# A change to a kernel

A Trainium2 kernel in raw Bass. Each change is traced through the code before it is run; then its result is given, and at the end why.

## The inputs

From the reference program:

~~~python
D_MODEL = 1024
BATCH = 1
SEQ = 512
DEPTH = 2
CHUNK = 64
N_META = 16
PAD_FRONT = 128 - N_META
Q_BLOCK = 128
NORM_EPS = 1e-6
NEG_INF = -1e30
A_HEADS = 8
A_DIM = 64
IDX_HEADS = 8
IDX_DIM = 64
IDX_SCALE = (IDX_DIM ** -0.5) * (IDX_HEADS ** -0.5)
TOPK_MAX = 256
B_HEADS = 4
B_DK = 64
B_DV = 128
GLA_GATE_RANK = 16
GLA_TAU = 16.0
C_HEADS = 4
C_DK = 64
C_DV = 128
ROPE_BASE = 10000.0
D_HEADS = 8
D_DIM = 64
REL_BUCKETS = 32
REL_MAX_DIST = 128
SPLIT_AB = (A_HEADS * A_DIM, A_HEADS * A_DIM, A_HEADS * A_DIM, A_HEADS * A_DIM,
            IDX_HEADS * IDX_DIM, IDX_DIM, IDX_HEADS,
            B_HEADS * B_DK, B_HEADS * B_DK, B_HEADS * B_DV, B_HEADS * B_DV, GLA_GATE_RANK)
SPLIT_CD = (C_HEADS * C_DK, C_HEADS * C_DK, C_HEADS * C_DV, C_HEADS * C_DV,
            D_HEADS * D_DIM, D_HEADS * D_DIM, D_HEADS * D_DIM, D_HEADS * D_DIM)
W_AB = sum(SPLIT_AB)
W_CD = sum(SPLIT_CD)
MIX_AB = A_HEADS * A_DIM + B_HEADS * B_DV
N_EVEN = (DEPTH + 1) // 2
def setup_inputs(seed=0):
    out = dict(first_inputs(seed))
    for name, value in second_inputs(seed + 1).items():
        if name != "x":
            out[name + "_2"] = value
    return out
def setup_inputs(seed=0):
    import zlib
    import numpy as np
    out = dict(_drawn_inputs(seed))
    spreads = {}
    factors = {'rel_bias': 6.849,
     'a_q_a_norm_2': 8.0,
     'a_kv_a_norm_2': 6.006,
     'a_q_head_norm_2': 8.0,
     'a_k_head_norm_2': 8.0,
     'ffn2_norm_2': 8.0,
     'a_pool_scale_2': 7.666}
    for name, (base, spread) in spreads.items():
        noise = np.random.default_rng([zlib.crc32(name.encode()), seed]).standard_normal(out[name].shape)
        drawn = base * np.exp(spread * noise) if base else spread * noise
        out[name] = __import__('jax').numpy.asarray(drawn.astype(out[name].dtype))
    for name, factor in factors.items():
        out[name] = (out[name] * factor).astype(out[name].dtype)
    return out
~~~

## The kernel

This version passes the check below. Parts that the changes do not touch are left out, as marked.

~~~python
import itertools
import numpy as np
import concourse.bass as bass
from concourse import mybir
from contextlib import ExitStack
F32 = mybir.dt.float32
F32R = mybir.dt.float32r
BF16 = mybir.dt.bfloat16
ALU = mybir.AluOpType
ACT = mybir.ActivationFunctionType
AX = mybir.AxisListType
P = 128
D = 1024
KT = D // P
SEQ = 512
META = 16
T = SEQ + META
PAD = P - META
CH = 64
NT = SEQ // P
DFF = 2816
FT = DFF // P
BC = 256
EXP_SAFE = 30.0
EPS = 1e-6
NEG = -1e30
TAKEN = -3e38
TOPK = 128
HEADS = 8
HD = 64
LH = 4
LV = 128
IDX_SCALE = (64 ** -0.5) * (8 ** -0.5)
MQK = 96
ROPE = 32
NFFN = 4
GROUPS = ((0, 8), (8, 8), (16, 6))
def token_tile(t):
    return (0, META) if t == 0 else (META + P * (t - 1), P)
def shape_constants():
    out = {}
    p = np.arange(P)
    out["ident"] = np.eye(P)
    out["flip"] = np.eye(P)[::-1]
    rot = np.zeros((P, P))
    for m in range(P):
        if m % HD < HD // 2:
            rot[m + HD // 2, m] = -1.0
        else:
            rot[m - HD // 2, m] = 1.0
    out["rot"] = rot
    half = HD // 2
# ... lines 53 to 186 left out
BLOCKS, FIRST, UNITS = weight_plan()
# ... lines 188 to 193 left out
def program(nc, inp, const_in, buckets_in, out, bias_line):
    ctx = ExitStack()
    sems = {}
    def S(name):
        if name not in sems:
            sems[name] = ctx.enter_context(nc.semaphore(name))
        return sems[name]
    ps = ctx.enter_context(nc.psum_tensor("ps", [P, 8, 512], F32))
# ... lines 202 to 215 left out
    def const(name, c0=0, n=None, rows=P):
        pack, at_, width = CONST[name]
        return K[pack][0:rows, at_ + c0:at_ + (width if n is None else c0 + n)]
# ... lines 219 to 244 left out
    MH = at("MH", GA, [P, KT, T], F32R)
# ... lines 246 to 339 left out
    mixh = lambda m: MH[:, m, :]
    mixl = lambda m: ML[:, m, :]
    mixparts = {"gla": lambda m: (MH[:, m:m + 4, :], ML[:, m:m + 4, :]), "dsa": lambda m: (MH[:, m:m + 4, :], ML[:, m:m + 4, :]),
# ... lines 343 to 381 left out
    def split_low(pool, b):
        pool.wait_ge(S("weights_high"), b + 1)
        k, w = BLOCKS[b].kts, blk_cols(b)
        for k0 in range(0, k, 2):
            ks = slice(k0, min(k, k0 + 2))
            ins = nc.gpsimd.tensor_tensor(wl[:, b % 2, ks, 0:w], raw[:, b % 2, ks, 0:w], wh[:, b % 2, ks, 0:w].bitcast(F32), ALU.subtract)
        ins.then_inc(S("weights_low"), 1)
# ... lines 389 to 519 left out
    def norm_act(act, name, h_ready):
# ... lines 521 to 534 left out
        if n.hi is None:
# ... lines 536 to 547 left out
    def norm_dve(dve, name):
# ... lines 549 to 562 left out
        for m in range(n.n):
            g = gain[:, n.gain_at + m:n.gain_at + m + 1]
            if n.hi is not None and m >= 2:
                low(m - 2)
                dve.wait_ge(S("norm_low"), m0 + m - 1)
            dst = n.plain(m) if n.hi is None else tmp[:, m % 2, 0:n.w]
            nc.vector.scalar_tensor_tensor(out=dst, in0=n.src(m), scalar=g, in1=rstd[:, 0:n.w],
                                           op0=ALU.mult, op1=ALU.mult).then_inc(S("normed"), 1)
        if n.hi is not None:
            low(n.n - 2)
            low(n.n - 1)
    def norm_ready(pe, name):
        m0 = tiles_before[name][1]
        return lambda k: pe.wait_ge(S("norm_low"), m0 + k + 1)
    def chain_of(*gens):
        for g in gens:
            yield from g
    chain = {}
    def step(eng, ins):
        key = "dve_step" if eng is dve_e[0] else "act_step" if eng is act_e[0] else "pool_step"
        chain[key] = chain.get(key, 0) + 1
        ins.then_inc(S(key), 1)
        eng.wait_ge(S(key), chain[key])
    dve_e, act_e = [None], [None]
    def tri_const(kind):
        return (lambda p_: const("chunk_tri")) if kind == "gla" else (lambda p_: const("decay", 256 * p_, 256))
    def gate_dve(dve, tag, i, src, gate, tile0, tile, off=0):
        gate_mul(dve, tag, i, src, gate, tile, off)
        gate_low(dve, tag, i, tile0, tile, off)
    def gate_mul(dve, tag, i, src, gate, tile, off=0):
        c0, n = token_tile(tile)
        c0 -= off
        dve.wait_ge(S(tag + "_turned"), i + 1)
        if i >= 2:
            dve.wait_ge(S(tag + "_mix_low"), i - 1)
        t4 = tmp[:, i % 2, 0:4 * n].rearrange("p (q c) -> p q c", q=4)
        s4 = src.rearrange("p (q c) -> p q c", q=4)[:, :, 0:n]
        if gate is None:
            ins = nc.vector.tensor_copy(t4, s4)
        else:
            ins = nc.vector.tensor_tensor(t4, s4, gate[:, :, c0:c0 + n], ALU.mult)
        ins.then_inc(S(tag + "_gated"), 1)
    def gate_low(dve, tag, i, tile0, tile, off=0):
        c0, n = token_tile(tile)
        c0 -= off
        t4 = tmp[:, i % 2, 0:4 * n].rearrange("p (q c) -> p q c", q=4)
        hi, lo = mixparts[tag](tile0)
        dve.wait_ge(S(tag + "_mix_high"), i + 1)
        nc.vector.tensor_tensor(lo[:, :, c0:c0 + n], t4, hi[:, :, c0:c0 + n].bitcast(F32), ALU.subtract).then_inc(S(tag + "_mix_low"), 1)
    def gate_act(act, tag, i, tile0, tile, off=0):
        c0, n = token_tile(tile)
        c0 -= off
        act.wait_ge(S(tag + "_gated"), i + 1)
        t4 = tmp[:, i % 2, 0:4 * n].rearrange("p (q c) -> p q c", q=4)
# ... lines 617 to 629 stand in the diff
        def rows_of(self, ti):
            return self.oa_first if ti == 0 and self.oa_first is not None else self.oa[:, ti % 2, :]
    def soft_pe(pe, A, ready):
        tg = A.tag
        ready(pe)
        N = len(A.steps)
        def scores(i):
            t, h = A.steps[i]
            c0, n = token_tile(t)
            c0 -= A.off
            w = A.width(t) // 2
            if i >= len(A.score_at):
# ... lines 642 to 647 stand in the diff
        def turn(i):
            t, h = A.steps[i]
            c0, n = token_tile(t)
            pe.wait_ge(S(tg + "_exp"), i + 1)
            if i >= len(A.turn_at) + A.skip:
                pe.wait_ge(S(tg + "_turned_out"), i + 1 - len(A.turn_at) - A.skip)
            if A.meta and i >= 1:
                pe.wait_ge(S(tg + "_meta_out"), i)
            if A.meta:
                last = nc.tensor.transpose(ps[0:META, A.meta_at, 0:n], A.lg[0:n, i % 2, 0:META], ident[0:n, 0:n])
            k0 = META if A.meta else 0
            for j in range(t):
                last = nc.tensor.transpose(ps[:, A.turn_at[i % len(A.turn_at)], j * P:j * P + n], A.lg[0:n, i % 2, k0 + j * P:k0 + (j + 1) * P], ident[0:n, 0:n])
            last.then_inc(S(tg + "_probs_turned"), 1)
        def values(i):
            t, h = A.steps[i]
            c0, n = token_tile(t)
            if i >= A.skip:
                pe.wait_ge(S(tg + "_turned_out"), i + 1 - A.skip)
            if A.meta:
                pe.wait_ge(S(tg + "_meta_out"), i + 1)
            if i >= len(A.value_at):
                pe.wait_ge(S(tg + "_values_out"), i + 1 - len(A.value_at))
            kts = ([0] if A.meta else []) + list(range(1, t + 1))
            for x, kt in enumerate(kts):
                kn = META if kt == 0 else P
                a0 = 4 * P if kt == 0 else (kt - 1) * P
                last = nc.tensor.matmul(ps[0:n, A.value_at[i % len(A.value_at)], 256:256 + HD], A.pt[0:kn, i % 2, a0:a0 + n], A.v(kt, h),
                                        start=(x == 0), stop=(x == len(kts) - 1))
            last.then_inc(S(tg + "_values"), 1)
        def mixed(ti):
            t = A.tiles[ti]
            c0, n = token_tile(t)
            i = HEADS * ti + HEADS - 1
            pe.wait_ge(S(tg + "_values_out"), i + 1)
            if A.mix_at in A.score_at:
                pe.wait_ge(S(tg + "_logits"), min(i + 2, N))
            if A.own_mix and ti:
                pe.wait_ge(S(tg + "_gated"), ti)
            for q in range(4):
                last = nc.tensor.transpose(ps[:, A.mix_at, q * P:q * P + n], A.rows_of(ti)[0:n, q * P:(q + 1) * P], ident[0:n, 0:n])
            last.then_inc(S(tg + "_turned"), 1)
        scores(0)
        for i in range(N):
            if i + 1 < N:
                scores(i + 1)
# ... lines 694 to 700 stand in the diff
        values(N - 1)
        mixed(len(A.tiles) - 1)
    def soft_dve(dve, A, ready):
        tg = A.tag
        ready(dve)
        N = len(A.steps)
        def logits(i):
            t, h = A.steps[i]
            c0, n = token_tile(t)
            w = A.width(t)
            dve.wait_ge(S(tg + "_scores"), i + 1)
            if i >= 2:
                dve.wait_ge(S(tg + "_probs_turned"), i - 1)
            b = A.bias(dve, i, t, h, n, w)
            nc.vector.scalar_tensor_tensor(out=halves(A.lg[0:n, i % 2, 0:w], w), in0=ps[0:n, A.score_at[i % len(A.score_at)]:A.score_at[i % len(A.score_at)] + 2, 0:w // 2],
                                           scalar=A.scale(t, n), in1=halves(b, w), op0=ALU.mult, op1=ALU.add).then_inc(S(tg + "_logits"), 1)
            dve.wait_ge(S(tg + "_logits"), i + 1)
            nc.vector.tensor_reduce(A.mx[0:n, i % 2, :], A.lg[0:n, i % 2, 0:w], AX.X, ALU.max, negate=True).then_inc(S(tg + "_max"), 1)
        def spread(i):
            t, h = A.steps[i]
            c0, n = token_tile(t)
            if A.meta:
                dve.wait_ge(S(tg + "_probs_turned"), i + 1)
                if i >= 2:
                    dve.wait_ge(S(tg + "_values"), i - 1)
                nc.vector.tensor_copy(A.pt[0:META, i % 2, 4 * P:4 * P + n], ps[0:META, A.meta_at, 0:n]).then_inc(S(tg + "_meta_out"), 1)
            dve.wait_ge(S(tg + "_exp"), i + 1)
            step(dve, nc.vector.reciprocal(A.mx[0:n, 2 + i % 2, :], A.mx[0:n, 2 + i % 2, :]))
        def out(i):
            t, h = A.steps[i]
            c0, n = token_tile(t)
            ti = i // HEADS
            dve.wait_ge(S(tg + "_values"), i + 1)
            if ti >= 2 and h == 0:
                dve.wait_ge(S(tg + "_turned"), ti - 1)
            nc.vector.tensor_scalar(A.rows_of(ti)[0:n, h * HD:(h + 1) * HD], ps[0:n, A.value_at[i % len(A.value_at)], 256:256 + HD],
                                    A.mx[0:n, 2 + i % 2, :], None, ALU.mult).then_inc(S(tg + "_values_out"), 1)
        logits(0)
        for i in range(N):
            if i + 1 < N:
                logits(i + 1)
# ... lines 742 to 752 stand in the diff
                out(i - 1)
                if not A.own_mix and i % HEADS == 0:
                    gate_dve(dve, tg, ti, ps[:, A.mix_at, :], A.gate, A.tile0, A.tiles[ti], A.off)
        out(N - 1)
        ti = len(A.tiles) - 1
        gate_dve(dve, tg, ti, ps[:, A.mix_at, :], A.gate, A.tile0, A.tiles[ti], A.off)
    def soft_act(act, A, ready):
        tg = A.tag
        ready(act)
        N = len(A.steps)
        def exps(i):
            t, h = A.steps[i]
            c0, n = token_tile(t)
            act.wait_ge(S(tg + "_max"), i + 1)
            if i >= 2:
                act.wait_ge(S(tg + "_values_out"), i - 1)
            w = A.width(t)
            nc.scalar.activation(A.lg[0:n, i % 2, 0:w], A.lg[0:n, i % 2, 0:w], ACT.Exp, bias=A.mx[0:n, i % 2, :],
                                 accum_out=A.mx[0:n, 2 + i % 2, :]).then_inc(S(tg + "_exp"), 1)
        def turned(i):
            t, h = A.steps[i]
            c0, n = token_tile(t)
            act.wait_ge(S(tg + "_probs_turned"), i + 1)
            if i >= 2:
                act.wait_ge(S(tg + "_values"), i - 1)
            nc.scalar.activation(A.pt[:, i % 2, 0:t * P], ps[:, A.turn_at[i % len(A.turn_at)], 0:t * P], ACT.Copy).then_inc(S(tg + "_turned_out"), 1)
        for i in range(N):
            exps(i)
            if i >= 1 + A.skip:
# ... lines 782 to 788 stand in the diff
    AFTER = ("mla", "ffn2", "conv", None)
    def ffn_blocks(f):
        b = FIRST[f"ffn{f}"]
        for t0, nt in GROUPS:
            yield b, t0, nt // 2
            b += nt + D // BC
    def ffn_act(act, f):
        late_root_act(act, f"ffn{f}")
        for b0, t0, pairs in ffn_blocks(f):
            for p_ in range(pairs):
                u = BLOCKS[b0 + 2 * p_].unit0
                for i in range(2):
                    act.wait_ge(S("evac_dve"), UNITS[u + i][1])
                    nc.scalar.activation(sg[:, i, :], sg[:, i, :], ACT.Silu).then_inc(S("gate_silu"), 1)
                split_high(act, b0 + 2 * p_ + 2)
                for i in range(2):
                    act.wait_ge(S("hidden"), FT * f + t0 + 2 * p_ + i + 1)
                    nc.scalar.activation(GH[:, 2 * p_ + i, :], tmp[:, i, 0:SEQ], ACT.Copy).then_inc(S("hidden_high"), 1)
                split_high(act, b0 + 2 * p_ + 3)
            for q in range(D // BC):
                if t0 == GROUPS[-1][0] and AFTER[f]:
                    late_act(act, AFTER[f], 2 * q)
                    late_act(act, AFTER[f], 2 * q + 1)
                split_high(act, b0 + 2 * pairs + q + 2)
    def ffn_dve(dve, f):
        late_scale_dve(dve, f"ffn{f}")
        r = both[:, :] if f == 0 else rstd[:, 0:SEQ]
        for b0, t0, pairs in ffn_blocks(f):
            for p_ in range(pairs):
                u = BLOCKS[b0 + 2 * p_].unit0
                done = FT * f + t0 + 2 * p_
                for i in range(2):
                    dve.wait_ge(S("unit_done"), u + i + 1)
                    nc.vector.tensor_tensor(sg[:, i, :], ps[:, bank_of(u + i), :], r, ALU.mult).then_inc(S("evac_dve"), 1)
                if f == 0 and t0 == 0:
                    final_gain_dve(dve, 2 * p_)
                    final_gain_dve(dve, 2 * p_ + 1)
                for i in range(2):
                    dve.wait_ge(S("unit_done"), u + i + 3)
                    nc.vector.tensor_tensor(tmp[:, i, 0:SEQ], ps[:, bank_of(u + 2 + i), :], r, ALU.mult).then_inc(S("evac_dve"), 1)
                    dve.wait_ge(S("evac_dve"), UNITS[u + 2 + i][1])
                    dve.wait_ge(S("gate_silu"), 16 + done + i + 1)
                    nc.vector.tensor_tensor(tmp[:, i, 0:SEQ], sg[:, i, :], tmp[:, i, 0:SEQ], ALU.mult).then_inc(S("hidden"), 1)
                    dve.wait_ge(S("hidden_high"), done + i + 1)
                    nc.vector.tensor_tensor(GL[:, 2 * p_ + i, :], tmp[:, i, 0:SEQ], GH[:, 2 * p_ + i, :].bitcast(F32),
                                            ALU.subtract).then_inc(S("hidden_low"), 1)
            for m in range(KT):
                u = BLOCKS[b0 + 2 * pairs].unit0 + m
# ... lines 837 to 870 left out
    def second_pool(pool):
        for b in range(FIRST["second"], len(BLOCKS)):
            split_low(pool, b)
# ... lines 874 to 1058 left out
                last.then_inc(S("kr_turned"), 1)
                pe.wait_ge(S("side_in"), 128)
                pe.wait_ge(S("pooled"), 4)
                pe.wait_ge(S("kr_out"), 1)
                for g in range(4):
                    nc.tensor.matmul(ps[:, 4 + g, :], wpool[:, g, :], ut[:, g, :], start=True, stop=True).then_inc(S("pool_mixed"), 1)
        for b in range(KV_UP, M_OUT):
            gemm(pe, b, lambda m: lath[:, 3 + m, :], lambda m: latl[:, 3 + m, :], norm_ready(pe, "kvlat") if b == KV_UP else None)
        pe.wait_ge(S("pool_scaled"), 4)
        n = 0
        for j in range(NT):
            for which in range(2):
                pe.wait_ge(S("head_normed"), n + 1)
                x = heads96(qtok[:, j, :] if which == 0 else ktok[:, :])
                for g in range(2):
                    if n >= 2:
                        pe.wait_ge(S("head_out"), 2 * (n - 2) + g + 1)
                    for h in range(4):
                        last = nc.tensor.transpose(ps[0:MQK, 4 + 2 * which + g, h * P:(h + 1) * P], x[:, 4 * g + h, :], ident)
                    last.then_inc(S("head_turned"), 1)
                n += 1
        soft_pe(pe, mla, lambda e: e.wait_ge(S("head_out"), 4 * NT))
        def mixed_ready(k):
            if k == 0:
                pe.wait_ge(S("mla_mix_low"), NT)
                pe.wait_ge(S("pool_low"), 4)
        for b in range(M_OUT, F1):
            gemm(pe, b, g2, gl2, mixed_ready if b == M_OUT else None)
        ffn_pe(pe, 1)
        ffn_pe(pe, 2)
        for b in range(C_IN, CV_OUT):
            gemm(pe, b, n2, l2, late_ready(pe, "conv") if b == C_IN else None, "conv" if b == C_IN else None)
        for b in range(CV_OUT, CV_OUT + 4):
            gemm(pe, b, g2, gl2, (lambda k: pe.wait_ge(S("conv_low"), k + 1)) if b == CV_OUT else None)
        ffn_pe(pe, 3)
        for g in range(2 * NT):
            t, k0 = g // 2, 4 * (g % 2)
            if g >= 4:
                pe.wait_ge(S("out_copied"), g - 3)
            for k in range(4):
                if g < 2:
                    pe.wait_ge(S("evac_dve"), UNITS[len(UNITS) - KT + k0 + k][1])
                last = nc.tensor.transpose(ps[:, 4 + g % 4, k * P:(k + 1) * P], H[:, k0 + k, META + t * P:META + (t + 1) * P], ident)
            last.then_inc(S("out_turned"), 1)
    OG = FIRST["out_gla"]
    og = [(OG + q, i) for q in range(4) for i in range(2)]
    def steps_in(units):
        return sum(BLOCKS[b].kts for b, i in units)
# ... lines 1107 to 1113 stand in the diff
        for i, n in enumerate(DSA_KSTEPS):
            done += n
            while x < len(dsa_units) and done >= steps_in(dsa_units[:x + 1]):
                ends.append(i)
                x += 1
        return ends
    DSA_ENDS = dsa_unit_ends()
    def dsa_evict_dve(dve, n):
        b, x = dsa_units[n]
        u = BLOCKS[b].unit0 + x
        if b < OG:
            ab_dve(dve, b, x)
        else:
            j = 2 * (b - OG) + x
            dve.wait_ge(S("unit_done"), u + 1)
            nc.vector.tensor_tensor(halves(H[:, j, :], T), banks(bank_of(u), T), halves(H[:, j, :], T), ALU.add).then_inc(S("evac_dve"), 1)
    def dsa_evict_act(act, n):
        b, x = dsa_units[n]
        if x == 1 and b < OG:
            ab_act(act, b, 0)
            ab_act(act, b, 1)
        elif x == 1:
            split_high(act, b + 2)
    def dsa_between(eng, i):
        for n, end in enumerate(DSA_ENDS):
            if eng is act_e[0]:
                if end == i - 1:
# ... lines 1141 to 1148 stand in the diff
               lambda kt, h: av[0:token_tile(kt)[1], kt, h * HD:(h + 1) * HD],
               lambda t: META + P * t, lambda t, n: rq[0:n, t:t + 1], None, 0, lg, pt, oa, mx, agT, 0, True, ((0,), (2,), 3, (4,), 7),
               None, dsa_between, oa_meta, lambda e: e.wait_ge(S("gate_silu"), 8))
    def units_of(name):
        b = FIRST[name]
        n = {"aq": 2, "ak": 2, "av": 2, "ag": 2, "bv": 2, "bg": 2, "iq": 2}.get(name, 1)
        return [(b + q, i) for q in range(n) for i in range(len(BLOCKS[b].evac))]
    PAIRS = HEADS // 2
    def strip_at(t):
        return T - P if t == 0 else SEQ - P * t
    def bm_of(i):
        return (bm_first if i < 3 * HEADS else bm)[:, i % 2, :]
    def dsa_bias(dve, i, t, h, n, w):
        if t == 0:
            return strip[0:n, h, 400:400 + w]
        dve.wait_ge(S("bias_masked"), i - HEADS + 1)
        return bm_of(i)[0:n, 0:w]
    dsa.bias = dsa_bias
    halfT = T // 2
    bq, bk, aq, ak = (units_of(n) for n in ("bq", "bk", "aq", "ak"))
    GLA_KSTEPS = [7, 7, 7, 7, 6, 6, 6, 6, 6, 6]
    GLA_FILL = [[x for n, x in enumerate(aq + ak) if sum(GLA_KSTEPS[:i]) < 8 * (n + 1) <= sum(GLA_KSTEPS[:i + 1])] for i in range(len(GLA_KSTEPS))]
    def index_pe(pe, steps):
        pe.wait_ge(S("evac_act"), evacs_before(FIRST["bv"], "A"))
        pe.wait_ge(S("evac_dve"), 1)
        for n in range(NT * PAIRS):
            j, p_ = n // PAIRS, n % PAIRS
            if n:
                pe.wait_ge(S("index_relu"), 2 * n)
            w = SCW[j] // 2
            for x in range(2):
                for h in range(2):
                    r = slice(h * HD, h * HD + HD)
                    last = nc.tensor.matmul(ps[:, 4 + 2 * h + x, 0:w], iqT[r, p_, j * P:(j + 1) * P], ikT[r, x * w:(x + 1) * w], start=True, stop=True)
                    if x == 1:
                        last.then_inc(S("index_scores"), 1)
            next(steps)
            next(steps)
            if n == 0:
                pe.wait_ge(S("evac_dve"), 2)
                for j in range(NT):
                    last = nc.tensor.matmul(ps[:, 2, j * 8:(j + 1) * 8], baw[32:40, META + j * P:META + (j + 1) * P], ident[32:40, 32:40],
                                            start=True, stop=True)
                last.then_inc(S("head_weights"), 1)
                pe.wait_ge(S("head_weights_out"), 1)
        pe.wait_ge(S("index_relu"), NT * HEADS)
        pe.wait_ge(S("side_in"), 16)
        for p_ in range(2):
# ... lines 1197 to 1408 left out
    class Linear:
        def __init__(self, tag, q_state, q_in, k_in, kf, kh, v, mask, decay, state, att, ob, stat, gate, tile0, prefix, center, zeta, off, junk, fill, act_unit, dve_unit, ksteps=None):
# ... lines 1411 to 1414 left out
            self.ksteps = [steps_in(x) for x in fill] if ksteps is None else ksteps
# ... lines 1416 to 1457 left out
    def lin_pe(pe, L, steps):
# ... lines 1459 to 1484 left out
        for i in range(L.first, NL_):
# ... lines 1486 to 1490 left out
            for _ in range(L.ksteps[i]):
# ... lines 1492 to 1603 left out
    def sb_pe(pe, steps):
# ... lines 1605 to 1659 left out
        for f in range(PHASES):
# ... lines 1661 to 1670 left out
            for _ in range(steps_in(SB_FILL[f][0])):
                next(steps)
            sums(f)
            for _ in range(steps_in(SB_FILL[f][1])):
# ... lines 1675 to 1767 left out
    def add_out_dve(dve, b, wide, after, scale=1.0):
# ... lines 1769 to 1776 left out
                nc.vector.scalar_tensor_tensor(out=H[:, m, META:T], in0=ps[:, bank_of(u), :], scalar=scale,
                                               in1=H[:, m, META:T], op0=ALU.mult, op1=ALU.add).then_inc(S("evac_dve"), 1)
            late_dve(dve, after, m)
    def out_base(b):
        return max(FIRST[n] for n in ("out_dsa", "out_sb", "mla_out", "conv_out") if FIRST[n] <= b)
    block = ctx.enter_context(nc.Block())
    @block.sync
    def _(sp):
        sp.dma_start(xm[:, :], inp["meta_tokens"]).then_inc(S("const_in"), 16)
        sp.dma_start(K[0][:, :], const_in[0]).then_inc(S("const_in"), 16)
        load_block(sp, 0)
        for t in range(NT):
            sp.dma_start(xt[:, t, :], inp["x"][0, t * P:(t + 1) * P, :]).then_inc(S(f"x_in_{t}"), 16)
        load_block(sp, 1)
        sp.dma_start(onehot[:, :], buckets_in).then_inc(S("bias_in"), 16)
        sp.dma_start(rb[:, :], inp["rel_bias"]).then_inc(S("bias_in"), 16)
        sp.dma_start(gate_w2[:, :], inp["gla_gate_w2"][0]).then_inc(S("side_in"), 16)
        for b in range(2, 4):
            load_block(sp, b)
        sp.wait_ge(S("bias_rows"), 2)
        sp.dma_start(bias_line, line[:, :]).then_inc(S("bias_stored"), 16)
        for b in range(4, FIRST["ag"] + 1):
            load_block(sp, b)
        sp.wait_ge(S("bias_stored"), 16)
        sp.wait_ge(S("gla_mix_low"), NT + 1)
        sp.dma_start(strip[:, :, :], bass.AP(bias_line.tensor, bias_line.offset, [[1, P], [BIAS_SPAN, HEADS], [1, T]])).then_inc(S("side_in"), 16)
        for b in range(FIRST["ag"] + 1, C0 + 2):
            load_block(sp, b)
        sp.wait_ge(S("unit_done"), units_before(C0))
        sp.dma_start(K[1][:, :], const_in[1]).then_inc(S("side_in"), 16)
        sp.dma_start(K[3][:, :], const_in[3]).then_inc(S("side_in"), 16)
        for b in range(C0 + 2, FIRST["second"] + 2):
            load_block(sp, b)
        second_sp(sp)
    @block.gpsimd
    def _(pool):
        for b in range(OG + 1):
            split_low(pool, b)
        for i in range(HEADS, 5 * HEADS):
            t, h = dsa.steps[i]
            if i == HEADS:
                pool.wait_ge(S("strip_out"), HEADS)
            if h == 0:
                pool.wait_ge(S("selected"), t)
            if i >= HEADS + 2:
                pool.wait_ge(S("dsa_logits"), i - 1)
            w = dsa.width(t)
            at_ = strip_at(t)
            if i == 3 * HEADS:
                pool.wait_ge(S("unit_done"), units_before(OG))
            nc.gpsimd.tensor_tensor(bm_of(i)[:, 0:w], strip[:, h, at_:at_ + w], score[:, SCO[t - 1]:SCO[t - 1] + w], ALU.add).then_inc(S("bias_masked"), 1)
            if i in (9, 14, 19, 27):
                split_low(pool, OG + 1 + (9, 14, 19, 27).index(i))
        for b in range(OG + 5, FIRST["second"]):
            split_low(pool, b)
        second_pool(pool)
    @block.scalar
    def _(act):
        act_e[0] = act
        for name, n in ROWS:
            src = inp[name]
            if len(src.shape) == 3:
                src = src.rearrange("a b c -> (a b) c")
            if len(src.shape) == 2:
                src = src.rearrange("a (r c) -> (a r) c", c=P)
            else:
                src = src.rearrange("(r c) -> r c", c=P)
            act.dma_start(rows[ROW_AT[name]:ROW_AT[name] + n, :], src).then_inc(S("rows_in"), 16)
        split_high(act, 0)
        for t in range(NT):
            act.wait_ge(S("turned_in"), 2 * t + 3)
            nc.scalar.activation(H[:, 4:8, META + t * P:META + (t + 1) * P], ps[:, 4 + (2 * t + 2) % 4, :].rearrange("p (k n) -> p k n", k=4),
                                 ACT.Copy).then_inc(S("h_done_act"), 1)
        act.wait_ge(S("gain_done"), 1)
        late_act(act, "ab", 0)
        late_act(act, "ab", 1)
        split_high(act, 1)
        for m in range(2, KT):
            late_act(act, "ab", m)
        act.wait_ge(S("bias_line_ps"), 1)
        nc.scalar.activation(line[:, 0:512], ps[0:HEADS, 7, :], ACT.Copy).then_inc(S("bias_rows"), 1)
        nc.scalar.activation(line[:, 512:BIAS_SPAN], ps[0:HEADS, 6, 0:BIAS_SPAN - 512], ACT.Copy).then_inc(S("bias_rows"), 1)
        for b in range(2):
            for i in range(2):
                ab_act(act, b, i)
        late_root_act(act, "ab")
        ab_act(act, FIRST["narrow"], 0)
        ab_act(act, FIRST["narrow"], 1)
        index_act(act)
        for b in range(FIRST["bv"], FIRST["aq"]):
            if b == FIRST["bv"] + 1:
                keys_act(act, gla)
            for i in range(len(BLOCKS[b].evac)):
                ab_act(act, b, i)
        lin_act(act, gla)
        for b, i in av_units[:NT + 1]:
            ab_act(act, b, i)
        lin_high(act, gla, NT)
        for b, i in av_units[NT + 1:]:
            ab_act(act, b, i)
        strips_act(act)
        soft_act(act, dsa, lambda e: None)
        for b in range(OG + 4, OG + 8):
            late_act(act, "cd", 2 * (b - OG - 4))
            late_act(act, "cd", 2 * (b - OG - 4) + 1)
            split_high(act, b + 2)
        late_root_act(act, "cd")
        for b in range(C0, FIRST["dq0"]):
            if b == FIRST["cg"]:
                keys_act(act, ret)
            for i in range(len(BLOCKS[b].evac)):
                cd_act(act, b, i)
        lin_act(act, ret)
        sb_act(act)
        for b in range(C_OUT, C_OUT + 4):
            late_act(act, "ffn0", 2 * (b - C_OUT))
            late_act(act, "ffn0", 2 * (b - C_OUT) + 1)
            split_high(act, b + 2)
        second_act(act)
    @block.vector
    def _(dve):
        dve_e[0] = dve
        step(dve, nc.vector.memset(reset[:, :], 1.0))
        nc.vector.memset(reset[:, 0:1], 0.0)
        step(dve, nc.vector.memset(reset[:, META:T].rearrange("p (c i) -> p c i", i=CH)[:, :, 0:1], 0.0))
        dve.wait_ge(S("turned_in"), 1)
        nc.vector.tensor_copy(H[:, :, 0:META], ps[:, 4, 0:KT * META].rearrange("p (k n) -> p k n", k=KT)).then_inc(S("h_done"), 1)
        dve.wait_ge(S("gain_turned"), 1)
        nc.vector.tensor_copy(gain[:, 0:NROWS], ps[:, 0, 0:NROWS]).then_inc(S("gain_done"), 1)
        for t in range(NT):
            dve.wait_ge(S("turned_in"), 2 * t + 2)
            nc.vector.tensor_copy(H[:, 0:4, META + t * P:META + (t + 1) * P], ps[:, 4 + (2 * t + 1) % 4, :].rearrange("p (k n) -> p k n", k=4)).then_inc(S("h_done"), 1)
        for m in range(KT):
            late_dve(dve, "ab", m)
        dve.wait_ge(S("gain_done"), 1)
        g1, g2 = ROW_AT["final_g"], ROW_AT["ffn1_norm_2"]
        step(dve, nc.vector.tensor_tensor(gain[:, NROWS:NROWS + KT], gain[:, g1:g1 + KT], gain[:, g2:g2 + KT], ALU.mult))
        late_scale_dve(dve, "ab")
        dve.wait_ge(S("parts_ready"), 1)
        nc.vector.tensor_scalar(rq[0:META, 0:1], rtok[0:META, 0:1], HD ** -0.5, None, ALU.mult)
        step(dve, nc.vector.tensor_scalar(rq[:, 1:NT + 1], rtok[:, 1:NT + 1], HD ** -0.5, None, ALU.mult))
        ab_dve(dve, FIRST["narrow"], 0)
        ab_dve(dve, FIRST["narrow"], 1)
        index_dve(dve)
        for _ in topk_steps(dve, (0, 1)):
            pass
        for b in (FIRST["bg"], FIRST["bg"] + 1):
            for i in range(2):
                ab_dve(dve, b, i)
        rounds = topk_steps(dve, (2, 3))
        def some_rounds(i):
            for _ in range(2):
                next(rounds)
        dve.wait_ge(S("gate_silu"), 4)
# ... lines 1931 to 1940 stand in the diff
        late_scale_dve(dve, "cd")
        dve.wait_ge(S("side_in"), 64)
        nc.vector.tensor_copy(ident16[:, :], ident)
        nc.vector.tensor_copy(mask16[:, :], const("not_before")).then_inc(S("mask_in"), 1)
        for b in range(C0, FIRST["dq0"]):
            if b == FIRST["cv"] + 1:
                for i in range(4):
                    rotate_dve(dve, i)
                decayed_dve(dve)
            for i in range(len(BLOCKS[b].evac)):
                cd_dve(dve, b, i)
        lin_dve(dve, ret)
        sb_dve(dve)
        for b in range(C_OUT, C_OUT + 4):
            add_out_dve(dve, b, False, "ffn0")
        second_dve(dve)
    @block.tensor
    def _(pe):
        n1, l1 = (lambda m: NH1[:, m, :]), (lambda m: NL1[:, m, :])
        nx, lx = (lambda m: NH1[:, m, META:T]), (lambda m: NL1[:, m, META:T])
        pe.wait_ge(S("const_in"), 32)
        for k in range(KT):
            last = nc.tensor.transpose(ps[:, 4, k * META:(k + 1) * META], xm[:, k * P:(k + 1) * P], ident[0:META, 0:META])
        last.then_inc(S("turned_in"), 1)
        pe.wait_ge(S("rows_in"), 16 * len(ROWS))
        nc.tensor.transpose(ps[:, 0, 0:NROWS], rows[:, :], ident[0:NROWS, 0:NROWS]).then_inc(S("gain_turned"), 1)
        for g in range(2 * NT):
            t, k0 = g // 2, 4 * (g % 2)
            if k0 == 0:
                pe.wait_ge(S(f"x_in_{t}"), 16)
            if g >= 3:
                if g % 2 and g >= 5:
                    pe.wait_ge(S("h_done_act"), (g - 3) // 2)
                else:
                    pe.wait_ge(S("h_done"), 1 if g == 3 else (g - 2) // 2 + 1)
            for k in range(4):
                last = nc.tensor.transpose(ps[:, 4 + (g + 1) % 4, k * P:(k + 1) * P], xt[:, t, (k0 + k) * P:(k0 + k + 1) * P], ident)
            last.then_inc(S("turned_in"), 1)
        pe.wait_ge(S("gain_done"), 1)
        ready = late_ready(pe, "ab")
        for ks in (range(0, 4), range(4, KT)):
            for b in range(2):
                pe.wait_ge(S("weights_low"), b + 1)
                for k in ks:
                    ready(k)
                    for i in range(2):
                        gemm_k(pe, b, i, k, nx, lx)
            if ks[0] == 0:
                pe.wait_ge(S("bias_in"), 32)
                pe.wait_ge(S("h_done"), NT + 1)
                pe.wait_ge(S("h_done_act"), NT)
                nc.tensor.matmul(ps[0:HEADS, 7, :], rb[:, :], onehot[:, 0:512], start=True, stop=True)
                nc.tensor.matmul(ps[0:HEADS, 6, 0:BIAS_SPAN - 512], rb[:, :], onehot[:, 512:BIAS_SPAN], start=True, stop=True).then_inc(S("bias_line_ps"), 1)
        late_sum_pe(pe, "ab")
        gemm(pe, FIRST["narrow"], n1, l1)
        pe.wait_ge(S("bias_rows"), 2)
        pe.wait_ge(S("norm_root"), roots_before["ab"] + 1)
        index_pe(pe, unit_steps(pe, bq + bk, n1, l1))
        for b in range(FIRST["bv"], FIRST["aq"]):
            if b == FIRST["bv"] + 1:
                pe.wait_ge(S("gla_scaled"), 1)
                keys_pe(pe, gla)
            gemm(pe, b, n1, l1)
        pe.wait_ge(S("gla_scaled"), 3)
        pe.wait_ge(S("evac_act"), evacs_before(FIRST["bg"], "A"))
        pe.wait_ge(S("evac_dve"), evacs_before(FIRST["aq"], "D"))
        lin_pe(pe, gla, unit_steps(pe, aq + ak, n1, l1))
        dense = chain_of(unit_steps(pe, av_units + ag, n1, l1),
                         unit_steps(pe, og, lambda m: MH[:, 4 + m, :], lambda m: ML[:, 4 + m, :]))
        for _ in range(steps_in(av_units[:NT + 1])):
            next(dense)
        lin_turn(pe, gla, NT)
        for _ in range(steps_in(av_units[NT + 1:])):
            next(dense)
        pe.wait_ge(S("gla_gated"), NT + 1)
        strips_pe(pe)
        pe.wait_ge(S("strip_out"), HEADS)
        def dsa_fill(i):
            if i == 6:
                pe.wait_ge(S("gla_mix_low"), NT + 1)
# ... lines 2021 to 2026 stand in the diff
                pe.wait_ge(S("dsa_mix_low"), NT + 1)
        for b in range(OG + 4, OG + 8):
            gemm(pe, b, lambda m: MH[:, m, :], lambda m: ML[:, m, :], out_ready if b == OG + 4 else None)
        pe.wait_ge(S("side_in"), 64)
        n1, l1 = (lambda m: NH1[:, m, :]), (lambda m: NL1[:, m, :])
        nx, lx = (lambda m: NH1[:, m, META:T]), (lambda m: NL1[:, m, META:T])
        for b in range(C0, FIRST["dq0"]):
            if b == FIRST["cv"] + 1:
                rotate_pe(pe)
            elif b == FIRST["cg"]:
                pe.wait_ge(S("rotary_done"), 4)
                keys_pe(pe, ret)
            elif b == FIRST["dk"] + 1:
                pe.wait_ge(S("ret_keys_out"), NT + 1)
            hi, lo = (nx, lx) if BLOCKS[b].form == "F" else (n1, l1)
            gemm(pe, b, hi, lo, late_ready(pe, "cd") if b == C0 else None, "cd" if b == C0 else None)
        pe.wait_ge(S("rotary_done"), 5)
        pe.wait_ge(S("evac_act"), evacs_before(FIRST["dv0"], "A"))
        pe.wait_ge(S("evac_dve"), evacs_before(FIRST["dq0"], "D"))
        lin_pe(pe, ret, chain_of(unit_steps(pe, dq0, nx, lx), unit_steps(pe, dv0, n1, l1)))
        def ret_mixed(gen):
            pe.wait_ge(S("ret_mix_low"), NT)
            yield from gen
        pe.wait_ge(S("mask_in"), 1)
        sb_pe(pe, chain_of(unit_steps(pe, dg0 + dq1, nx, lx), unit_steps(pe, dv1, n1, l1), unit_steps(pe, dg1, nx, lx),
                           ret_mixed(unit_steps(pe, oret, lambda m: MHr[:, m, :], lambda m: MLr[:, m, :]))))
        for q0 in (0, 2):
            for ks in ((0, 1, 2), (3,)):
                for q in (q0, q0 + 1):
                    b = C_OUT + q
                    pe.wait_ge(S("weights_low"), b + 1)
                    for i in range(2):
                        if ks[0] == 0:
                            wait_slot(pe, BLOCKS[b].unit0 + i)
                        for k in ks:
                            pe.wait_ge(S("sb_mix_low"), k + 1)
                            gemm_k(pe, b, i, k, lambda m: MHs[:, m, :], lambda m: MLs[:, m, 0:SEQ])
        second_pe(pe)
    return ctx
def kernel(**inputs):
    import concourse.bacc as bacc
    from concourse.bass_utils import run_bass_kernel_spmd as run
    nc = bacc.Bacc("TRN2", target_bir_lowering=False, num_devices=1)
    arrays, inp = {}, {}
    for name in inputs:
        a = np.ascontiguousarray(inputs[name])
        arrays["in_" + name] = a
        inp[name] = nc.dram_tensor("in_" + name, a.shape, F32, kind="ExternalInput").ap()
# ... lines 2075 to 2079 left out
    with program(nc, inp, [inp[f"const{i}"] for i in range(4)], inp["buckets"], out, bias_line):
        pass
    r = run(nc, [arrays], core_ids=[0])
    return r.results[0]["out_0"]
~~~

## The check

Each version is built for the chip and then run in the instruction-level simulator with its race detector on. The run must end, and the outputs must be finite and agree with the reference within bounds. A version can fail by a data race, a semaphore race, a deadlock, NaN or inf, wrong values, a read of memory that it has not written, or a refusal by the build. The simulator fills memory that was never written with NaN and refuses most reads of bytes that still belong to an earlier tile.

## Change 1, to the kernel above

~~~diff
--- before.py
+++ after.py
@@ -617,13 +617,13 @@
         nc.scalar.activation(mixparts[tag](tile0)[0][:, :, c0:c0 + n], t4, ACT.Copy).then_inc(S(tag + "_mix_high"), 1)
     class Soft:
         def __init__(self, tag, tiles, q, k, v, width, scale, bias, off, lg, pt, oa, mx, gate, tile0, meta, banks, fill=None, between=None,
-                     oa_first=None, gate_ready=None):
+                     oa_first=None, gate_ready=None, spare=None):
             self.tag, self.tiles, self.q, self.k, self.v = tag, tiles, q, k, v
             self.width, self.scale, self.bias, self.off, self.lg, self.pt = width, scale, bias, off, lg, pt
             self.oa, self.mx, self.gate, self.tile0, self.meta = oa, mx, gate, tile0, meta
             self.score_at, self.turn_at, self.meta_at, self.value_at, self.mix_at = banks
             self.fill, self.between = fill, between
-            self.oa_first, self.gate_ready = oa_first, gate_ready
+            self.oa_first, self.gate_ready, self.spare = oa_first, gate_ready, spare
             self.own_mix = self.mix_at not in self.score_at and self.mix_at != self.meta_at
             self.skip = HEADS * meta
             self.steps = [(t, h) for t in tiles for h in range(HEADS)]
@@ -642,6 +642,8 @@
                 pe.wait_ge(S(tg + "_logits"), i + 1 - len(A.score_at))
             if i % HEADS == 2 and i > HEADS and A.mix_at in A.score_at:
                 pe.wait_ge(S(tg + "_gated"), i // HEADS)
+            if A.spare:
+                A.spare(i)
             for x in range(2):
                 last = nc.tensor.matmul(ps[0:n, A.score_at[i % len(A.score_at)] + x, 0:w], A.q(h, c0, n), A.k(h, x * w, w), start=True, stop=True)
             last.then_inc(S(tg + "_scores"), 1)
@@ -694,7 +696,7 @@
             turn(i)
             if i >= 1:
                 values(i - 1)
-                if i % HEADS == 0:
+                if i % HEADS == (1 if A.own_mix else 0) and i > 1:
                     mixed(i // HEADS - 1)
             if A.fill:
                 A.fill(i)
@@ -742,11 +744,11 @@
             if A.between:
                 A.between(dve, i)
             ti = i // HEADS - 1
-            if A.own_mix and ti >= 0 and i % HEADS == 1:
+            if A.own_mix and ti >= 0 and i % HEADS == 2:
                 if A.gate_ready:
                     A.gate_ready(dve)
                 gate_mul(dve, tg, ti, ps[:, A.mix_at, :], A.gate, A.tiles[ti], A.off)
-            if A.own_mix and ti >= 0 and i % HEADS == 2:
+            if A.own_mix and ti >= 0 and i % HEADS == 3:
                 gate_low(dve, tg, ti, A.tile0, A.tiles[ti], A.off)
             spread(i)
             if i >= 1:
@@ -782,7 +784,7 @@
                 turned(i - 1)
             if A.between:
                 A.between(act, i)
-            if i % HEADS == (1 if A.own_mix else 0) and i > 1:
+            if i % HEADS == (2 if A.own_mix else 0) and i > 2:
                 gate_act(act, tg, i // HEADS - 1, A.tile0, A.tiles[i // HEADS - 1], A.off)
         turned(N - 1)
         gate_act(act, tg, len(A.tiles) - 1, A.tile0, A.tiles[-1], A.off)
@@ -1107,7 +1109,8 @@
     AV, AG = FIRST["av"], FIRST["ag"]
     av_units = [(AV + q, i) for q in range(2) for i in range(NT + 1)]
     ag = [(AG + q, i) for q in range(2) for i in range(2)]
-    DSA_KSTEPS = [8, 8, 4, 4, 4, 4, 2, 2] + [1, 1, 2, 1, 1, 2, 2, 2] + [1] * 8 + [1, 0] * 8
+    DSA_KSTEPS = [8, 8, 4, 4, 4, 4, 2, 2] + [1] * 24 + [1, 0] * 4
+    DSA_SPARE = [0] * 6 + [6] * 18 + [0] * 8 + [0, 6] * 4
     dsa_units = ag + og
     def dsa_unit_ends():
         ends, done, x = [], 0, 0
@@ -1141,8 +1144,6 @@
                     dsa_evict_act(eng, n)
             elif end == i - 1:
                 dsa_evict_dve(eng, n)
-        if eng is dve_e[0]:
-            dsa.rounds(i)
     dsa = Soft("dsa", [0, 1, 2, 3, 4],
                lambda h, c0, n: aqT[(h % 2) * HD:(h % 2) * HD + HD, h // 2, c0:c0 + n],
                lambda h, c0, n: akT[(h % 2) * HD:(h % 2) * HD + HD, h // 2, c0:c0 + n],
@@ -1931,10 +1932,8 @@
         lin_dve(dve, gla, some_rounds)
         lin_normalise(dve, gla, NT)
         lin_gate(dve, gla, NT)
-        def dsa_rounds(i):
-            for _ in itertools.islice(rounds, 1):
-                pass
-        dsa.rounds = dsa_rounds
+        for _ in rounds:
+            pass
         soft_dve(dve, dsa, lambda e: e.wait_ge(S("strip_out"), HEADS))
         for b in range(OG + 4, OG + 8):
             add_out_dve(dve, b, True, "cd")
@@ -2021,6 +2020,12 @@
             for _ in range(DSA_KSTEPS[i]):
                 next(dense)
         dsa.fill = dsa_fill
+        def dsa_spare(i):
+            if DSA_SPARE[i] and i == 6:
+                pe.wait_ge(S("gla_mix_low"), NT + 1)
+            for x in range(DSA_SPARE[i]):
+                nc.tensor.matmul(ps[:, 0, 0:T // 2], MH[:, 4 + x % 4, 0:P], MH[:, 5, 0:T // 2], start=True, stop=True)
+        dsa.spare = dsa_spare
         soft_pe(pe, dsa, lambda e: None)
         def out_ready(k):
             if k == 0:
~~~

### Trace

1. Hunks in order.
 - `Soft.__init__`: new `spare=None`, stored as `A.spare`.
 - `scores`: calls `A.spare(i)` after the logits wait and before the score matmuls.
 - `soft_pe`: for `own_mix`, `mixed` moves from i%8==0 to i%8==1, with `i > 1`.
 - `soft_dve`: `gate_mul` moves from i%8==1 to 2, `gate_low` from 2 to 3.
 - `soft_act`: `gate_act` moves from i%8==1 to 2, with `i > 2`.
 - `DSA_KSTEPS` is respread and `DSA_SPARE` is new; `DSA_ENDS` follows from the former.
 - `dsa_between` no longer runs `dsa.rounds(i)`; the vector block drains `rounds` before `soft_dve`.
 - `dsa_spare`: six matmuls into bank 0, reading `MH` 4..7.

2. Spare operands. dsa banks are `((0,), (2,), 3, (4,), 7)`. Output is `ps[:, 0, 0:264]` in fp32, 264 of 512 columns, one bank. Both inputs are F32R slices of `MH`. Does an engine still read bank 0 then? For i>=1 the line before waits `dsa_logits` >= i, so logits(i-1), the reader of banks 0 and 1, has finished. The score matmul follows on the same TensorE queue; the Trainium skill (PSUM page) states that matmuls start and complete in program order. It starts with `start=True`, so the junk is overwritten where logits read. No bank conflict.

3. Are `MH` 4..7 written? First spare is i=6, as `[0] * 6 + [6] * 18` gives, and `dsa_spare` waits `gla_mix_low` >= NT+1 there. `lin_gate(dve, gla, NT)` stands on VectorE before `rounds` and `soft_dve`, and the strip DMA in the sync block already needs the same count. The dsa mix writes `MH[:, 0:4]` (tile0 0). The last spare is in scores(39), issued in trip 38 before fill(38), which still runs an og k-step on the same tiles. That read is covered.

4. Moved gates. `own_mix` holds: 7 is not in (0,) and is not 3. Trip 9 on TensorE: values(8), then mixed(0), waiting `dsa_values_out` >= 8, which out(7) gives in VectorE trip 8. VectorE trip 10: `gate_mul` waits `dsa_turned` >= 1, from TensorE trip 9; ahead of it logits(11) needs `dsa_probs_turned` >= 10, that is turn(9), also in trip 9. ScalarE trip 10 runs `gate_act` on `dsa_gated` >= 1; VectorE trip 11 runs `gate_low` on `dsa_mix_high` >= 1. Row reuse: out(24) writes slot 1 and waits `dsa_turned` >= 2, from trip 17. These orders hold.

5. Rounds moved. The body of `topk_steps` is left out, so its own waits cannot be checked. The Pool block waits on `selected`, which now arrives no later relative to dsa trips than before. Nothing printed fails here.

6. K-steps. The ag units have 8 k-tiles (D = 1024), four units, 32; the og units have 4 (512 rows of gla mix), eight units, 32; total 64. Old list: 36 + 12 + 8 + 8 = 64. New list: 36 + 24 + 4 = 64, with length 8 + 24 + 8 = 40. `DSA_SPARE` is 6 + 18 + 8 + 8 = 40. The generator is not exhausted.

7. New `DSA_ENDS`. Cumulative sums: 8, 16, 20, 24, 28, 32, 34, 36 for i = 0..7, then one more per trip up to i=31 and one more every second trip from i=32: 40 at i=11, 44 at 15, 48 at 19, 52 at 23, 56 at 27, 60 at 31, 64 at 38. So og units 0..7 end at 7, 11, 15, 19, 23, 27, 31, 38. Old ends: 7, 10, 13, 15, 19, 23, 30, 38. Each eviction is at trip end + 1, and the last is 39, inside the loop.

8. What hangs on those ends? `dsa_evict_act` for x==1 runs `split_high(act, b + 2)`. For (OG,1), (OG+1,1), (OG+2,1) the ScalarE trips were 11, 16, 24 and become 12, 20, 28. They serve blocks OG+2, OG+3, OG+4. The loop after `soft_act` starts with `split_high` of OG+6, so nothing printed there does it earlier; the body of `split_high` is left out, but its block order follows these calls.

9. The consumer on Pool is unchanged: `if i in (9, 14, 19, 27): split_low(pool, OG + 1 + ...)`. That is OG+1 at 9, OG+2 at 14, OG+3 at 19, OG+4 at 27. `split_low` opens with `pool.wait_ge(S("weights_high"), b + 1)`. Does the high part still come first?
 - i=14, block OG+2: ScalarE trip 12 supplies it, and exps(12) needs only bias 12, already issued. Closed.
 - i=19, block OG+3: ScalarE trip 20 supplies it. In that trip `exps(i)` stands before `A.between(act, i)`.

10. Following i=19 through. exps(20) waits `dsa_max` >= 21. That comes from logits(20) on VectorE, whose `dsa_bias` waits `bias_masked` >= 20 - 8 + 1 = 13. Pool increments it once per i from 8, so the 13th increment is Pool's i=20. Pool cannot reach i=20: after the i=19 add it stands in `split_low(pool, OG + 3)` until `weights_high` reaches OG+4. That increment waits behind exps(20) on ScalarE. The ring is Pool on ScalarE, ScalarE on VectorE, VectorE on Pool.

11. Is there a way out? ScalarE issues in order, so the split cannot overtake exps(20). In the old numbers the split of OG+3 was in trip 16, needing only bias 16, which Pool had issued before stopping at 19. The same ring would recur at i=27: the split of OG+4 is in trip 28, old trip 24.

12. Weighing. The spare matmuls, the likeliest place for a race, are closed by the `dsa_logits` wait and by `gla_mix_low`. The gate shifts are consistent. The respread k-steps delay a ScalarE split past the Pool position fixed by `(9, 14, 19, 27)`, and the resulting wait cycle does not depend on timing. The run should stop in dsa step 20 with Pool, ScalarE and VectorE waiting on each other.

Verdict before the run: it deadlocks (chance of passing: 3 in 100).

### Result

The version deadlocked.

~~~text
DeadlockException: Deadlock detected!
simulate(): machine quiescent with 34 timeline(s) still parked — deadlock:
  core 0 I-10629: parked on SemWait { wait: SyncWait { sync_type: semaphore, id: 120, ant_name: Some("dsa_logits"), wait_mode: sem_ge_imm, wait_value: Some(21), wait_reg: None }, receive_overhead_ns: 29 }
  core 0 I-2227: parked on SemWait { wait: SyncWait { sync_type: semaphore, id: 155, ant_name: Some("dsa_max"), wait_mode: sem_ge_imm, wait_value: Some(21), wait_reg: None }, receive_overhead_ns: 4 }
  core 0 I-228: parked on SemWait { wait: SyncWait { sync_type: semaphore, id: 109, ant_name: Some("weights_low"), wait_mode: sem_ge_imm, wait_value: Some(21), wait_reg: None }, receive_overhead_ns: 0 }
  core 0 I-5193: parked on SemWait { wait: SyncWait { sync_type: semaphore, id: 119, ant_name: Some("bias_masked"), wait_mode: sem_ge_imm, wait_value: Some(13), wait_reg: None }, receive_overhead_ns: 7 }
[cut]
~~~

## Trying a fix

Steps 9 to 11 found it: `dsa_max` >= 21 is exps(20), `bias_masked` >= 13 is logits(20), `dsa_logits` >= 21 is scores(21). The cut message omits Pool's wait. The tuple needs positions at or after ScalarE trips 20 and 28, keeping the respread counts.

~~~diff
--- before.py
+++ after.py
@@ -1827,6 +1827,6 @@
                 pool.wait_ge(S("unit_done"), units_before(OG))
             nc.gpsimd.tensor_tensor(bm_of(i)[:, 0:w], strip[:, h, at_:at_ + w], score[:, SCO[t - 1]:SCO[t - 1] + w], ALU.add).then_inc(S("bias_masked"), 1)
-            if i in (9, 14, 19, 27):
-                split_low(pool, OG + 1 + (9, 14, 19, 27).index(i))
+            if i in (9, 14, 22, 30):
+                split_low(pool, OG + 1 + (9, 14, 22, 30).index(i))
         for b in range(OG + 5, FIRST["second"]):
             split_low(pool, b)
~~~

Pool issues bias 22 before it waits for OG+3's high part, due in ScalarE trip 20, and bias 30 before OG+4's, due in trip 28. OG+3 is first needed in fill(28), where logits(29) can already proceed, so Pool reaches 22 first. OG+4 is needed only after `soft_pe`. Bias and split counts stay equal. The left-out bodies of `split_high` and `load_block`, and races hidden behind step 20, are the remaining risk; a pass is likely. Chance of passing: 88 in 100.

The patched version passed the check.

The pass confirms that the ring at step 20 is gone and that the split of OG+4 at 30 completes; the version was not run on a chip. The patch cures the fault and keeps all of change 1. By the bound given in the next section adds 20 and 28 would do as well, though no run tried them. The patch places the splits two adds later than that bound asks, and the low parts of OG+3 and OG+4 start three adds later than at 19 and 27. No other printed list of positions needs mending. No run tested the spare matmuls, the moved gates or the drained `rounds` alone.

## Why change 1 failed

The rule comes from the code: each engine's program blocks at its own wait, so a Pool split placed after add p may wait only for a ScalarE split in a trip no later than p. Before the change, trips 11, 16 and 24 lay under adds 14, 19 and 27. A chip would hang too (not run): the Trainium skill's hang guide lists an unsatisfiable set of semaphore waits as a cause.

The trace in hindsight. Step 10 decided it, with step 7's ends and step 9's Pool positions beneath it; all three hold when recounted. Step 5 rested on the left-out `topk_steps`, step 8 on the left-out `split_high`, and step 6 inferred the k-tile counts, which sum to the 64 of both lists. Step 11's second ring at i=27 was not run; the patched version moves that split to 30. The patched version keeps the spare matmuls, the moved gates and the drained `rounds`, so in the simulator its pass settles those doubts for the version as a whole.

To carry over. When a change respreads filler work that also fixes where one engine prepares data, recompute that step and compare it with every hard-coded step at which another engine waits for it, following the waits around the ring.
